# A change to a kernel

A Trainium2 kernel in raw Bass. Each change is traced through the code before it is run; then its result is given, and at the end why.

## The inputs

From the reference program:

~~~python
D_MODEL = 1024
BATCH = 1
SEQ = 512
DEPTH = 1
GRID_W = 64
CTX_LEN = 256
NA_HEADS = 8
NA_HEAD_DIM = 64
NA_WIDTH = NA_HEADS * NA_HEAD_DIM
NA_KH = 8
NA_KW = 16
NA_QB_W = 16
NA_KB_W = NA_QB_W + NA_KW
NA_NCB = GRID_W // NA_QB_W
HG_HEADS = 4
HG_DK = 128
HG_WIDTH = HG_HEADS * HG_DK
HG_CHUNK = 64
MIX_WIDTH = NA_WIDTH + HG_WIDTH
IN_COLS = 3 * NA_WIDTH + 5 * HG_WIDTH
PEER_HEADS = 8
PEER_NKEYS = 128
PEER_EXPERTS = PEER_NKEYS * PEER_NKEYS
PEER_TOPK = 16
PEER_DQ = 256
PEER_BLOCK = 128
N_MOD = 6
EPS = 1e-6
DEPTH_2 = 2
BLOCK = 128
RET_HEADS = 4
RET_DIM = 128
SB_HEADS = 8
SB_DIM = 64
DIFF_HEADS = 8
DIFF_DIM = 64
REL_BUCKETS = 32
REL_MAX_DIST = 128
D_FF = 2816
CONV_W = 3
ALPHA = (2 * DEPTH_2) ** 0.25
BETA = (8 * DEPTH_2) ** -0.25
LN_EPS = 1e-5
ROPE_BASE = 10000.0
RET_W = RET_HEADS * RET_DIM
SB_W = SB_HEADS * SB_DIM
EVEN_IN = 4 * RET_W + 3 * SB_W
EVEN_SPLITS = [RET_W, 2 * RET_W, 3 * RET_W, 4 * RET_W, 4 * RET_W + SB_W, 4 * RET_W + 2 * SB_W]
def setup_inputs(seed=0):
    out = dict(first_inputs(seed))
    for name, value in second_inputs(seed + 1).items():
        if name != "x":
            out[name + "_2"] = value
    return out
def setup_inputs(seed=0):
    import zlib
    import numpy as np
    out = dict(_drawn_inputs(seed))
    spreads = {}
    factors = {'b_mod': 4.555,
     'norm1': 4.495,
     'norm2': 13.128,
     'na_rpb': 8.0,
     'hg_lb': 4.556,
     'hg_norm': 5.717,
     'lam_q1_2': 8.0,
     'lam_k1_2': 8.0,
     'lam_q2_2': 42.44,
     'lam_k2_2': 33.528,
     'subln_g_2': 27.516,
     'conv_b_2': 6.339}
    for name, (base, spread) in spreads.items():
        noise = np.random.default_rng([zlib.crc32(name.encode()), seed]).standard_normal(out[name].shape)
        drawn = base * np.exp(spread * noise) if base else spread * noise
        out[name] = jnp.asarray(drawn.astype(out[name].dtype))
    for name, factor in factors.items():
        out[name] = (out[name] * factor).astype(out[name].dtype)
    return out
~~~

## The kernel

This version passes the check below. Parts that the changes do not touch are left out, as marked.

~~~python
from contextlib import ExitStack
import concourse.bass as bass
import numpy as np
from concourse import mybir
F32 = mybir.dt.float32
F32R = mybir.dt.float32r
U32 = mybir.dt.uint32
U8 = mybir.dt.uint8
ALU = mybir.AluOpType
ACT = mybir.ActivationFunctionType
AX = mybir.AxisListType
P = 128
D = 1024
KT = D // P
S = 512
# ... lines 16 to 18 left out
NCB = GRID_W // QB
# ... lines 20 to 23 left out
PEER_HEADS, NKEYS, TOPK = 8, 128, 16
SLOTS = PEER_HEADS * TOPK
TT = S // P
RET_HEADS, SB_HEADS, DIFF_HEADS = 4, 8, 8
# ... lines 28 to 66 left out
NORM_FROM = {name: KT * j for j, name in enumerate(("h1", "hc", "h2", "x2", "x3", "x4", "x5", "out"))}
# ... lines 68 to 75 left out
def build(nc, t):
    ctx = ExitStack()
    place = {}
    with ctx:
# ... lines 80 to 88 left out
        def sem(name):
            return ctx.enter_context(nc.semaphore(name))
        RING = sb("RING", [P, NSLOT, BLK * P])
        RHI = sb("RHI", [P, NSLOT, BLK * P], F32R)
        XL, XC = sb("XL", [P, KT, S]), sb("XC", [P, KT, C])
        HL, HC = sb("HL", [P, KT, S]), sb("HC", [P, KT, C])
# ... lines 95 to 101 left out
        STAT = sb("STAT", [P, S])
# ... lines 103 to 105 left out
        PS = ctx.enter_context(nc.psum_tensor("PS", [P, 8 * 512], F32))
        PEER_UV = nc.dram_tensor("peer_uv", (NKEYS * NKEYS, 2 * D), F32, kind="Internal").ap()
        def bank(b, a=0, n=512):
            return PS[:, b * 512 + a:b * 512 + a + n]
        def ar(a, n):
            return AR[:, a:a + n]
# ... lines 112 to 114 left out
        s_in = sem("inputs_landed")
        w_landed = [sem(f"chunk_landed{j}") for j in range(NSLOT)]
        chunk_used = sem("chunk_used")
        phase = sem("phase_done")
        dve_step, act_step, pool_step = sem("vector_step"), sem("scalar_step"), sem("gpsimd_step")
        w_high, w_split = sem("chunk_high_parts"), sem("chunk_split")
        x_split = sem("activations_split")
        norm_out = sem("norm_out")
        s_out = sem("output_written")
        def barrier(eng, n):
            eng.drain().then_inc(phase, 1)
            eng.wait_ge(phase, 4 * n)
# ... lines 127 to 153 left out
        VW = ar(12288, 4096).rearrange("p (a b) -> p a b", a=4)
        VC = ar(16384, 1024).rearrange("p (a b) -> p a b", a=4)
        MIX = ar(23552, 4096).rearrange("p (a b) -> p a b", a=8)
        EW = ar(27648, 3072)
        SQ = ar(0, 6144)
        def parts_at(a, n=KT):
            return over("AR", F32R, [P, n, S], a)
# ... lines 161 to 164 left out
        FACTS = (parts_at(0, FT), parts_at(FT * S, FT))
        SB_CONST = over("AR", F32R, [P, 3, P])
        SBW = 1280
        SBS = [[over("AR", F32R, [P, SBW], 512 + SBW * (2 * j + x)) for x in range(2)] for j in range(2)]
        STRIPS = [[over(n, F32R, [P, 4, S], a) for n, a in x] for x in ((("XC", 0), ("HC", 0)),
                                                                        (("AR", 12288), ("AR", 14336)))]
        FULL = ar(FT * S, FT * S).rearrange("p (a b) -> p a b", a=FT)
        def rotary(eng, steps, src, dst, tmp):
            x1, x2 = (src.rearrange("p (n x) s -> p x n s", x=2)[:, x] for x in range(2))
            y1, y2 = (dst.rearrange("p (n x) s -> p x n s", x=2)[:, x] for x in range(2))
            cos, sin = (c.unsqueeze(1).to_broadcast([P, 2, S]) for c in (COS, SIN))
# ... lines 176 to 187 left out
        HLF, HCF, XCF = (x[:].rearrange("p k s -> p (k s)") for x in (HL, HC, XC))
        BT = EW.rearrange("p (h k m) -> p h k m", h=NA_HEADS, k=NA_KH)
        HM = HLF[:, 3072:3584].bitcast(U8)
        MROWS = [ar(8192, 512), EW[:, 2048:2560], STAT[:]]
# ... lines 192 to 195 left out
        NP_ = [HLF[:, 512 * j:512 * j + 512] for j in range(4)]
        NPT = [HLF[:, 2048 + 512 * j:2560 + 512 * j] for j in range(2)]
        NBM = [HCF[:, 256 * j:256 * j + 256] for j in range(4)]
        NA_STEPS = NA_HEADS // 2 * NCB
        HALVES = [slice(0, 64), slice(64, P)]
        NEGMAX, ROWSUM, ROWINV = (SMALL[:, 32 * j:32 * j + 32] for j in range(3))
        B = HLF[:, 0:3072]
        QE, AT, QK = [ar(0, 2048), ar(2048, 2048)], [ar(4096, 2048), ar(6144, 2048)], ar(8192, 2048)
        SS = [x.rearrange("p (h n v) -> p h n v", h=HG_HEADS, n=TT) for x in (XCF, HCF)]
# ... lines 205 to 220 left out
        IDX = XCF[:, 0:512].bitcast(U32)
        GATE, RAW, GA = XCF[:, 512:1024], XCF[:, 1024:1536], XCF[:, 1536:2048]
        ROWS_UV = [ar(4096 + 2 * D * j, 2 * D) for j in range(6)] + [
            RHI_F[:, 2 * j:2 * j + 2, :].rearrange("p a b -> p (a b)") for j in range(2)]
        WEIGHT = HCF[:, 1152:1664]
        NDIAG = 8
        DIAG = HCF[:, 128:128 + NDIAG * P].rearrange("p (a b) -> p a b", a=NDIAG)
        PO = HLF.rearrange("p (a b) -> p a b", a=TT)
        four = lambda a: ar(a, 2048).rearrange("p (a b) -> p a b", a=4)
        RQ, RK, RG, SBQ, SBK, RV, SV, RQR, RKR = (four(2048 * j) for j in range(9))
        COS, SIN = ar(18432, 512), ar(18944, 512)
        DECAY = four(19456)
        PAST, NPAST, NTRI, NONE = (ar(21504 + 128 * j, 128) for j in range(4))
        SDEC = NP_
# ... lines 235 to 241 stand in the diff
        DQH = over("AR", F32R, [P, KT, S], 24576)
        DKH = [over("AR", F32R, [P, S], 28672 + S * h)[:] for h in range(4)] + [
            over("HL", F32R, [P, S], 3072 + S * h)[:] for h in range(2)] + [
            over("AR", F32R, [P, S], 16384 + S * h)[:] for h in (6, 7)]
        DLATE = 6
        MIX3S = parts_at(16384), parts_at(20480)
        DO = eight(20480)
        DV = ar(8192, 4096).rearrange("p (a b) -> p a b", a=TT)
        DP = [[x[:, a + 512 * r:a + 512 * r + 512] for r in range(2)] for x, a in ((HLF, 0), (HLF, 1024), (AR, 16384))]
        DWT = [HLF[:, 2048 + 512 * j:2560 + 512 * j] for j in range(2)]
        DNM, DRS, DRI = SMALL[:, 0:64], SMALL[:, 64:128], SMALL[:, 128:192]
        LAMS, NLAM, SUBG = SMALL[:, 192:198], SMALL[:, 198:199], SMALL[:, 199:200]
        DSS = DROOT = SMALL[:, 200:232]
        DJUNK = [STAT[:, P * j:P * j + P] for j in range(TT)]
        DBY_POOL = 7
        s_bt, s_hm, masks_ready = sem("bias_table_landed"), sem("level_masks_landed"), sem("level_masks_ready")
        s_keys, s_even, s_strip = sem("keys_landed"), sem("even_tables_landed"), sem("strips_landed")
        cs_ready, mod_ready = sem("silu_c_ready"), sem("modulation_ready")
        rows_clear, mod_rows, mod_turned = sem("modulation_rows_clear"), sem("modulation_rows"), sem("modulation_turned")
        ctx_sq, ctx_sum, ctx_root, ctx_scaled = sem("ctx_sq"), sem("ctx_sum"), sem("ctx_root"), sem("ctx_scaled")
        n1 = {"use": 0, **{k: sem(f"n1_{k}") for k in ("sq", "sum", "root", "scaled")}}
        rms_sems = {k: sem(f"rms_{k}") for k in ("res", "sq", "sum", "root", "scaled")}
        n2, nf = ({"use": j, **rms_sems} for j in range(2))
        ln_sems = {k: sem(f"ln_{k}") for k in ("res", "sq", "sum", "root", "scaled", "mean", "dev")}
        ln = [{"use": j, **ln_sems} for j in range(4)]
        def after(eng, s, key, n, per):
            eng.wait_ge(s[key], s["use"] * per + n)
        v_turned, eye_ready = sem("v_turned"), sem("eye_ready")
        proj = [sem(f"proj{j}_evacuated") for j in range(3)]
        na = {k: sem(f"na_{k}") for k in ("bias", "s", "max", "exp", "p", "t", "pt", "av", "o", "inv")}
        lb_ready = sem("lower_bound_ready")
        hg_sems = {k: sem(f"hg_{k}") for k in ("f", "lf", "ready", "qe", "at", "d", "e", "qk", "a", "p", "kd", "kt",
                                               "kz", "u")}
        hg = [{"use": d, **hg_sems} for d in range(2)]
        ho = {k: sem(f"ho_{k}") for k in ("o", "sq", "sum", "root")}
        wq_evac, ht_full, ht_evac = sem("wq_evacuated"), sem("ht_full"), sem("ht_evacuated")
        pk_s, pk_sc, pk_top, pk_exp, pk_idx = (sem(f"pk_{k}") for k in ("s", "sc", "top", "exp", "idx"))
        uv_copied, uv_copied_late = sem("peer_uv_copied"), sem("peer_uv_copied_late")
        row_landed = [sem(f"row_landed{j}") for j in range(NROW)]
        row_used, dotted = sem("rows_used"), sem("rows_dotted")
# ... lines 282 to 287 stand in the diff
        up_sems = {k: sem(f"up_{k}") for k in ("c", "half", "evac", "sg", "full", "high", "act", "down")}
        up = [{"use": l, **up_sems} for l in range(2)]
        df = {k: sem(f"df_{k}") for k in ("lam", "lams", "lame", "late", "s", "max", "exp", "w", "t", "wt", "av", "o",
                                          "squares", "root", "scaled", "scaled_last", "turned")}
        dv_evac = sem("dv_evacuated")
        def copy_rows(eng, i, done):
            rows, x = slice(COPY_ROWS * (i // 2), COPY_ROWS * (i // 2 + 1)), i % 2
            eng.dma_start(PEER_UV[rows, D * x:D * x + D], t[("peer_u", "peer_v")[x]][rows]).then_inc(done, 16)
        nc_block = ctx.enter_context(nc.Block())
        @nc_block.sync
        def _(sp):
            sp.dma_start(XL[:], t["xl"]).then_inc(s_in, 16)
            sp.dma_start(PAR[:], t["par"]).then_inc(s_in, 16)
            sp.dma_start(XC[:], t["xc"]).then_inc(s_in, 16)
# ... lines 302 to 317 left out
        def _(pool):
# ... lines 319 to 323 left out
            pool.dma_start(XCF, t["level_masks"]).then_inc(s_hm, 16)
            pool.wait_ge(s_bt, 16)
            for i in range(2 * NA_STEPS):
                pair, b = divmod(i // 2, NCB)
                h = 2 * pair + i % 2
# ... lines 329 to 337 left out
            pool.tensor_copy(HM, XCF).then_inc(masks_ready, 1)
            pool.memset(MROWS[2], 0.0).then_inc(phase, 1)
            pool.wait_ge(phase, 4 * 3)
            for d in range(2):
                s = hg[d]
                pool.memset(AT[d], 0.0).then_inc(s["at"], 1)
                after(pool, s, "ready", 1, 1)
                for y in range(14):
# ... lines 346 to 349 left out
                    ev = EW[:, 1024 * half:1024 * half + 1024].rearrange("p (n m) -> p n m", m=2 * m)
                    lo, hi = slice(0, m), slice(m, 2 * m)
# ... lines 352 to 354 left out
                    pool.tensor_tensor(ev[:, :, qs], bv[:, :, qs], ref, ALU.subtract)
                    pool.tensor_tensor(ev[:, :, ks], ref, bv[:, :, ks], ALU.subtract).then_inc(s["d"], 1)
                after(pool, s, "qk", 14, 14)
                bu, last = B.rearrange("p (u s) -> p u s", u=24), (P - 1 if d == 0 else 0)
                pool.tensor_tensor(EW.rearrange("p (u s) -> p u s", u=24),
# ... lines 360 to 369 left out
            pool.wait_ge(pk_s, 16)
            for i, (tt, lo, hi) in enumerate(PARTS):
                pool.wait_ge(pk_idx, i + 1)
                for j in range(lo, hi):
                    n = SLOTS * tt + j
                    if n >= NROW:
                        pool.wait_ge(row_used, n - NROW + 1)
                    pool.indirect_dma_start(ROWS_UV[n % NROW], None, PEER_UV,
                                            bass.IndirectOffsetOnAxis(ap=IDX[:, n:n + 1], axis=0)
                                            ).then_inc(row_landed[n % NROW], 16)
            barrier(pool, 8)
            for dst, name in ((COS, "cos"), (SIN, "sin"), (ar(19456, 2048), "decay"), (ar(21504, 512), "sb_masks")):
                pool.dma_start(dst, t[name]).then_inc(s_even, 16)
            barrier(pool, 9)
# ... lines 384 to 390 stand in the diff
            for h in range(DBY_POOL):
                pool.wait_ge(df["root"], h + 1)
                for ib in range(TT):
                    o = DO[:, h, P * ib:P * ib + P]
                    ins = pool.tensor_scalar(o, o, DROOT[:, TT * h + ib:TT * h + ib + 1], None, ALU.mult)
                ins.then_inc(df["scaled"], 1)
            for n in range(16, 18):
                barrier(pool, n)
        @nc_block.tensor
        def _(pe):
            def split(name, k):
                pe.wait_ge(x_split, SPLIT_FROM[name] + k + 1)
            def parts(c, k):
                return part(RHI, c, P * k, P), part(RLO, c, P * k, P)
            def tile(xs, k, cols=slice(None)):
                return [x[:, k, cols] for x in xs]
            def tiles(c, n, xs, name, to, free, base=0, xs2=None, to2=None, follow=None, lead=None):
# ... lines 408 to 410 left out
                for k in range(KT if together else 0):
# ... lines 412 to 414 left out
                    for i in range(together):
                        mm = three_passes(to(i), parts(c + i, k), tile(xs, k), pe, k == 0, k == KT - 1)
# ... lines 417 to 420 left out
                for i in range(together, n):
# ... lines 422 to 428 left out
                    for k in range(KT):
                        mm = three_passes(to(b), parts(c + i, k), tile(xs, k), pe, k == 0, k == KT - 1)
# ... lines 431 to 440 left out
            def token_tiles(c, stationary, first, free, base):
                if free is not None:
                    pe.wait_ge(free, base)
                for j in range(4):
                    pe.wait_ge(w_split, nth_split(c + j) + 1)
                    for i, (xs, cols) in enumerate(stationary):
                        for x in range(2):
                            k = 2 * j + x
                            w = [part(ring, c + j, 512 * x, 512) for ring in (RHI, RLO)]
                            mm = three_passes(bank(first + i), tile(xs, k, cols), w, pe, k == 0, k == KT - 1)
                    mm.then_inc(chunk_used, 1)
                return base + len(stationary)
            def token_columns(n):
                return slice(P * n, P * n + P)
            def total(b, src, ready, n=S, piece=None):
                for k in range(KT):
                    if piece is not None:
                        pe.wait_ge(ready, piece * (k + 1))
                    mm = pe.matmul(bank(b, 0, n), ONES[:], src[:, k, :], start=(k == 0), stop=(k == KT - 1))
# ... lines 460 to 473 left out
            def modulation(c, i, b):
                weights(pe, c + i)
                for k in range(KT):
                    mm = pe.matmul(row_of(bank(b), i), CS[:, 2 * k:2 * k + 2], part(RING, c + i, P * k, P),
                                   start=(k == 0), stop=(k == KT - 1), skip_group_check=True)
# ... lines 479 to 509 left out
            for i in range(10):
                pe.wait_ge(free, b - 2)
                src, n = (VW, i) if i < 8 else (VC, i - 8)
                for a in range(4):
                    mm = pe.transpose(bank(b % 3, P * a, P), src[:, a, token_columns(n)], IDN[:])
# ... lines 515 to 524 left out
            def na_scores(t):
                pair, b = divmod(t, NCB)
# ... lines 527 to 529 left out
                for x, r in enumerate(HALVES):
                    pe.matmul(bank(2 * (t % 2) + x, 256, 256), QT[r, pair, P * b:P * b + P], KC[r, pair, :],
                              start=True, stop=True)
                for x, r in enumerate(HALVES):
                    win = KL[r, pair, :].rearrange("p (r w) -> p r w", r=ROWS)[:, :, KC0[b]:KC0[b] + KB]
                    pe.matmul(bank(2 * (t % 2) + x, 0, 256), QT[r, pair, P * b:P * b + P], win, start=True, stop=False)
# ... lines 536 to 546 left out
            def na_values(t):
                pair, b = divmod(t, NCB)
# ... lines 549 to 551 left out
                for j, w in enumerate((2 * b, 2 * b + 1, 8, 9)):
                    for x, r in enumerate(HALVES):
                        mm = pe.matmul(bank(6 + t % 2, 0, P)[r, :], V[:, w, 64 * (2 * pair + x):64 * (2 * pair + x) + 64],
                                       NPT[x][:, P * j:P * j + P], start=(j == 0), stop=(j == 3), skip_group_check=True)
                mm.then_inc(na["av"], 1)
# ... lines 557 to 571 left out
            for d in range(2):
# ... lines 573 to 590 left out
                for b in range(6):
                    for j in range(4):
                        a = 512 * b + P * j
                        mm = pe.transpose(PS[:, a:a + P], EW[:, a:a + P], IDN[:])
# ... lines 595 to 612 left out
            for h in range(HG_HEADS):
                pe.wait_ge(ho["sq"], h + 1)
                pe.matmul(bank((4, 5, 1, 0)[h]), ONES[:], HLF[:, 2048 + 512 * h:2560 + 512 * h], start=True,
# ... lines 616 to 624 left out
            def turn_tokens(i):
                tt, half = divmod(i, 2)
# ... lines 627 to 657 left out
                if k >= 3:
                    after(pe, nf, "res", k - 2, KT)
                for tt in range(TT):
                    mm = pe.transpose(bank(k % 3, P * tt, P), PO[:, tt, P * k:P * k + P], IDN[:])
                mm.then_inc(po_t, 1)
            for k in range(KT):
                rms(nf)(k)
            passing(pe, 9)
            keep_clock(5, 13)
            free = proj[1]
            b = 0
            for name in ("rq", "rk", "rg", "sq", "sk"):
                b = tiles(FIRST[name], 4, X2S, "x2", main, free, b)
            for name, first in (("rv", 4), ("sv", 0)):
# ... lines 672 to 700 stand in the diff
            for h in range(RET_HEADS):
                pe.wait_ge(rt["sq"], h + 1)
                pe.matmul(bank(4 + h), ONES[:], RSQ[:, h, :], start=True, stop=True).then_inc(rt["var"], 1)
            keep_clock(0, 12)
            barrier(pe, 11)
# ... lines 706 to 719 stand in the diff
                b = 3 * (h % 2)
                npast, ntri, none = (SB_CONST[:, n, :] for n in range(3))
                def add(bb, at, n, lhs, a):
                    for x in SBS[h % 2]:
                        mm = pe.matmul(bank(b + bb, at, n), lhs, x[:, a:a + n], start=False, stop=True,
                                       skip_group_check=True)
                    return mm
                pe.matmul(bank(b, 0, 512), IDN_R[:], npast.unsqueeze(1).to_broadcast([P, 4, P]), start=False, stop=True,
                          skip_group_check=True)
                add(0, 0, 512, ntri, 0)
                add(1, 0, 384, ntri, 512)
                add(2, 0, 384, ntri, 896)
                add(1, 0, 384, none, 128)
                add(1, 128, 256, none, 896)
                add(1, 256, 128, none, 1152)
# ... lines 735 to 750 stand in the diff
                if h + 1 < SB_HEADS:
# ... lines 752 to 761 stand in the diff
            variance(ln[0])
            passing(pe, 13)
            keep_clock(5, 15)
            def ffn(l):
                u, c0 = up[l], FIRST[f"up{l}"]
                pe.wait_ge(w_split, nth_split(c0 + 2) + 1)
                pe.wait_ge(u["evac"], 2 * FT * l + 3)
                for k in range(KT):
                    split(("x3", "x5")[l], k)
                    for j in range(3):
                        mm = three_passes(bank(j), parts(c0 + j, k), tile(XFS, k), pe, k == 0, k == KT - 1)
                        if k == KT - 1:
                            mm.then_inc(chunk_used, 1)
                weights_up(pe, u, c0, 0, 3)
# ... lines 776 to 821 left out
            def df_scores(i):
                h, ib = divmod(i, TT)
# ... lines 824 to 828 left out
                q, k = slice(P * ib, P * ib + P), slice(0, n)
                to = [bank(2 * (i % 2) + x, 0, n) for x in range(2)]
                for x in range(2):
                    for m, y in enumerate(STRIPS):
                        pe.matmul(to[x], IDN_R[:], y[h // 4][:, h % 4, S - n:S], start=(m == 0), stop=False)
                for a, b, last in ((DQH[:, h], DKH[h], False), (DQH[:, h], DKL[:, h], False), (DQL[:, h], DKH[h], True)):
                    for x in range(2):
                        r = slice(64 * x, 64 * x + 64)
                        mm = pe.matmul(to[x], a[r, q], b[r, k], start=False, stop=last)
# ... lines 838 to 845 left out
            def df_values(i):
                h, ib = divmod(i, TT)
# ... lines 848 to 855 left out
                mm.then_inc(df["av"], 1)
# ... lines 857 to 865 left out
            def turn_head(h):
# ... lines 867 to 876 left out
                mm.then_inc(df["turned"], 1)
# ... lines 878 to 888 left out
        def _(act):
# ... lines 890 to 892 left out
            def root(out, src, scale, eps):
                steps.done(act.activation(out, src, ACT.Ln, scale=scale, bias=par(eps)))
                steps.wait()
                return act.activation(out, out, ACT.Exp, scale=-0.5)
            def rms(s, gain, shift, to):
                act.preload_act_table_set(LN_EXP)
                for k in range(KT):
                    after(act, s, "res", k + 1, KT)
                    act.activation(ar(S * k, S), XL[:, k, :], ACT.Square).then_inc(s["sq"], 1)
                after(act, s, "sum", 1, 1)
                root(STAT[:], bank(6), 1.0 / D, "eps").then_inc(s["root"], 1)
                scale(s, gain, shift, to)
            def scale(s, gain, shift, to):
                for k in range(KT):
                    after(act, s, "scaled", k + 1, KT)
                    act.activation(to[:, k, :], HL[:, k, :], ACT.Identity, scale=gain(k), bias=shift(k)).then_inc(norm_out, 1)
            def layer_norm(s, g, b):
                act.preload_act_table_set(LN_EXP)
                for k in range(KT):
                    after(act, s, "dev", k + 1, KT)
                    act.activation(ar(S * k, S), HL[:, k, :], ACT.Square).then_inc(s["sq"], 1)
# ... lines 914 to 916 left out
            def evacuate_rows(n, c, b):
                act.wait_ge(rows_clear, (1, 2, 2)[n])
                for q in range(4):
                    chunk(c + 4 * q + 3)
                    rows = slice(32 * q, 32 * q + 2)
# ... lines 922 to 924 left out
            act.activation(SQ[:, 4096:6144], XCF, ACT.Square).then_inc(ctx_sq, 1)
# ... lines 926 to 969 left out
            for d, name in enumerate(("zf", "zb")):
# ... lines 971 to 984 left out
            for t in range(NA_STEPS + 2):
                if t >= 2:
                    for x in range(2):
                        act.wait_ge(na["t"], 2 * t + x - 3)
                        if t >= 3:
                            act.wait_ge(na["av"], t - 2)
                        act.activation(NPT[x], bank(4 + x), ACT.Copy).then_inc(na["pt"], 1)
                if t < NA_STEPS:
                    for x in range(2):
# ... lines 994 to 997 left out
                        act.activation(NP_[i % 4], bank(2 * (t % 2) + x), ACT.Exp, bias=NEGMAX[:, i:i + 1],
                                       accum_out=ROWSUM[:, i:i + 1]).then_inc(na["exp"], 1)
            barrier(act, 3)
            for d in range(2):
# ... lines 1002 to 1006 left out
                act.activation(EW, EW, ACT.Ln).then_inc(s["lf"], 1)
                after(act, s, "ready", 1, 1)
                act.activation(QE[d], B[:, 0:2048], ACT.Exp).then_inc(s["qe"], 1)
                last = P - 1 if d == 0 else 0
                act.activation(EB[d].unsqueeze(2), B.rearrange("p (u s) -> p u s", u=24)[:, :, last:last + 1],
                               ACT.Exp).then_inc(s["qe"], 1)
                for y in range(14):
                    after(act, s, "d", y + 1, 15)
                    e = EW[:, 1024 * (y % 2):1024 * (y % 2) + 1024]
                    act.activation(e, e, ACT.Exp).then_inc(s["e"], 1)
                after(act, s, "d", 15, 15)
                act.activation(EW, EW, ACT.Exp).then_inc(s["e"], 1)
# ... lines 1019 to 1023 left out
            for h in range(HG_HEADS):
                act.wait_ge(ho["o"], h + 1)
                act.activation(HLF[:, 512 * h:512 * h + 512], bank(h), ACT.Copy)
                act.activation(HLF[:, 2048 + 512 * h:2560 + 512 * h], bank(h), ACT.Square).then_inc(ho["sq"], 1)
            for h in range(HG_HEADS):
                act.wait_ge(ho["sum"], h + 1)
                root(EW[:, 512 * h:512 * h + 512], bank((4, 5, 1, 0)[h]), 1.0 / P, "eps").then_inc(ho["root"], 1)
# ... lines 1031 to 1035 left out
            for i in range(16 + 2):
# ... lines 1037 to 1041 left out
                if i >= 2:
                    q = i - 2
                    if q < 2 * TT:
                        tt, half = divmod(q, 2)
# ... lines 1046 to 1050 left out
            def top_exp(i):
                lo, hi = PARTS[i][1:]
                act.wait_ge(pk_top, i + 1)
                act.activation(EXPV[:, lo:hi], EXPV[:, lo:hi], ACT.Exp).then_inc(pk_exp, 1)
            top_exp(0)
            for tt in range(TT):
                for j in range(0, SLOTS, 2):
# ... lines 1058 to 1060 left out
                    for i, (tile_of, lo, hi) in enumerate(PARTS):
# ... lines 1062 to 1079 left out
            rms(nf, lambda k: par("norm_f")[:, k:k + 1], lambda k: 0.0, XL)
            barrier(act, 9)
            free = proj[1]
            b = 0
            for name, dst, func, by in (("rq", RQ, ACT.Copy, 1.0), ("rk", RK, ACT.Copy, 1.0), ("rg", RG, ACT.Silu, 1.0),
                                        ("sq", SBQ, ACT.Copy, 0.125), ("sk", SBK, ACT.Copy, 1.0)):
                for i in range(4):
                    chunk(FIRST[name] + i)
                    act.activation(dst[:, i, :], bank(b % 3), func, scale=by).then_inc(free, 1)
                    b += 1
            for name, dst, first in (("rv", RV, 4), ("sv", SV, 0)):
                chunk(FIRST[name] + 3)
                for i in range(TT):
                    act.activation(dst[:, i, :], bank(first + i), ACT.Copy).then_inc(free, 1)
# ... lines 1094 to 1100 stand in the diff
                act.activation(RSQ[:, h, :], RO[:, h, :], ACT.Square).then_inc(rt["sq"], 1)
            for h in range(RET_HEADS):
                act.wait_ge(rt["var"], h + 1)
                root(RST[:, h, :], bank(4 + h), 1.0 / P, "ln_eps").then_inc(rt["root"], 1)
            barrier(act, 11)
            wide = lambda a: PS[:, a * 512:(a + 2) * 512].rearrange("p (n s) -> p n s", n=2)[:, :, 0:384]
# ... lines 1107 to 1116 stand in the diff
                    act.wait_ge(st["read"], h - 1)
                x = SBL[h % 2]
                act.activation(x[:, 0:512], bank(3 * (h % 2)), ACT.Abs)
                steps.done(act.activation(tail(x), wide(3 * (h % 2) + 1), ACT.Abs))
                steps.wait()
                steps.done(act.activation(x, x, ACT.Exp, scale=-1.0))
                steps.wait()
                act.activation(x, x, ACT.Ln, bias=par("one")).then_inc(st["l"], 1)
                if h >= 1:
                    sb_exp(h - 1)
            sb_exp(SB_HEADS - 1)
            barrier(act, 12)
            def ln_params(name, l):
                a = PCOL[name][0] + KT * l
                return PAR[:, a:a + KT]
            def ffn(l):
                u, cw, cb = up[l], PCOL["conv_w"][0] + 3 * 2 * FT * l, PCOL["conv_b"][0] + 2 * FT * l
                c0 = FIRST[f"up{l}"]
                def pair(g, j):
# ... lines 1136 to 1145 left out
                with act.Fori(0, 2 * FT // BLK) as g:
                    for j in range(4):
                        pair(g, j)
                for j in range(2 * FT % BLK // 2):
                    pair(2 * FT // BLK, j)
# ... lines 1151 to 1163 left out
            act.activation(LAMS[:, 2:4], bank(7, 0, 2), ACT.Exp).then_inc(df["lame"], 1)
# ... lines 1165 to 1168 left out
            for i in range(n_df + 4):
                if i < n_df:
# ... lines 1171 to 1174 left out
                    for x in range(2):
                        act.activation(DP[i % 3][x][:, 0:n], bank(2 * (i % 2) + x, 0, n), ACT.Exp,
                                       bias=DNM[:, 2 * i + x:2 * i + x + 1],
                                       accum_out=DRS[:, 2 * i + x:2 * i + x + 1]).then_inc(df["exp"], 1)
                if 2 <= i < n_df + 2:
# ... lines 1180 to 1182 left out
                    if k >= 2:
                        act.wait_ge(df["av"], k - 1)
                    act.activation(DWT[k % 2][:, 0:n], bank(4 + k % 2, 0, n), ACT.Copy).then_inc(df["wt"], 1)
                if i >= 4:
                    k = i - 4
                    act.wait_ge(df["av"], k + 1)
# ... lines 1189 to 1199 left out
        def _(dve):
# ... lines 1201 to 1215 left out
            def split_tile(x, hi, lo, to, n=1):
                steps.done(dve.tensor_copy(hi, x))
                steps.wait()
                dve.tensor_tensor(lo, x, hi.bitcast(F32), ALU.subtract).then_inc(to, n)
# ... lines 1220 to 1222 left out
            def split_mix(*which):
                for k in which or range(KT):
                    split_tile(MIX[:, k, :], MIXS[0][:, k, :], MIXS[1][:, k, :], x_split)
            def finish(s, src, name, x, parts):
                after(dve, s, "root", 1, 1)
                for k in range(KT + 2):
                    if k < KT:
                        dve.tensor_tensor(HL[:, k, :], src[:, k, :], STAT[:], ALU.mult).then_inc(s["scaled"], 1)
# ... lines 1231 to 1270 left out
            for t in range(NA_STEPS + 3):
# ... lines 1272 to 1284 left out
                if t >= 3:
                    pair, b = divmod(t - 3, NCB)
                    dve.wait_ge(na["av"], t - 2)
                    dve.tensor_copy(MIX[:, pair, :].rearrange("p (r w) -> p r w", r=ROWS)[:, :, QB * b:QB * b + QB],
# ... lines 1289 to 1296 left out
            for d in range(2):
# ... lines 1298 to 1305 left out
                dve.tensor_scalar(EW, Z[d], LN_MIN, None, ALU.max).then_inc(s["f"], 1)
                after(dve, s, "lf", 1, 1)
                turn = (lambda x: x) if d == 0 else (lambda x: x[:, ::-1])
                for u in range(24):
                    dve.tensor_tensor_scan(turn(B[:, P * u:P * u + P]), ONES[:], turn(EW[:, P * u:P * u + P]), 0.0,
# ... lines 1311 to 1314 left out
                after(dve, s, "at", 1, 1)
# ... lines 1316 to 1322 left out
                for y in range(14):
                    m, a = 1 << (y // 2), 1024 * (y % 2)
                    view = lambda x: x[:, a:a + 1024].rearrange("p (n m) -> p n m", m=2 * m)
                    lo, hi = slice(0, m), slice(m, 2 * m)
# ... lines 1327 to 1329 left out
                    dve.tensor_tensor(view(QK)[:, :, qs], view(EW)[:, :, qs], view(HQ)[:, :, qs], ALU.mult)
                    dve.tensor_tensor(view(QK)[:, :, ks], view(EW)[:, :, ks], view(Z[d])[:, :, ks],
# ... lines 1332 to 1335 left out
                dve.tensor_tensor(EW, EW, Z[d], ALU.mult).then_inc(s["kd"], 1)
# ... lines 1337 to 1349 left out
            for h in range(HG_HEADS):
                o, r = HLF[:, 512 * h:512 * h + 512], EW[:, 512 * h:512 * h + 512]
# ... lines 1352 to 1354 left out
                dve.scalar_tensor_tensor(MIX[:, 4 + h, :], o, par("hg_norm")[:, h:h + 1], G[:, h, :], ALU.mult, ALU.mult)
# ... lines 1356 to 1402 left out
            def best_pairs(i, between):
# ... lines 1404 to 1407 left out
                heads, cols = range(h0, h1), slice(lo, hi)
                both = slice(2 * lo, 2 * hi)
# ... lines 1410 to 1433 left out
                by_head = lambda x: x[:, cols].rearrange("p (h k) -> p h k", k=TOPK)
# ... lines 1435 to 1437 left out
                steps.done(dve.tensor_scalar(POSH[:, cols], POS[:, cols], 4, None, ALU.logical_shift_right))
                steps.done(dve.tensor_scalar(POSL[:, cols], POS[:, cols], 15, None, ALU.bitwise_and))
                steps.wait()
                steps.done(dve.tensor_copy(POSHF[:, cols], POSH[:, cols]))
                steps.done(dve.tensor_copy(POSLF[:, cols], POSL[:, cols]))
# ... lines 1443 to 1445 left out
                for e, rank in ((eq, POSHF), (eq2, POSLF)):
                    steps.done(dve.tensor_tensor(e.rearrange("p (n a) -> p n a", a=TOPK),
                                                 rank[:, cols].unsqueeze(2).to_broadcast([P, n, TOPK]), ranks, ALU.is_equal))
                    between(2)
                steps.wait()
                for x, e in enumerate((eq, eq2)):
                    ev = e.rearrange("p (h k a) -> p h k a", k=TOPK, a=TOPK)
                    steps.done(dve.tensor_tensor(ev, ev, keys[:, :, x, :].unsqueeze(2).to_broadcast(grid), ALU.mult))
                    between(2)
                steps.wait()
                for e, sel in ((eq, SEL1), (eq2, SEL2)):
                    steps.done(dve.tensor_reduce(sel[:, cols], e.rearrange("p (n a) -> p n a", a=TOPK), AX.X, ALU.add))
                    between(2)
                steps.wait()
                one = slice(SLOTS * tt + lo, SLOTS * tt + hi)
                dve.scalar_tensor_tensor(IDX[:, one], SEL1[:, cols], float(NKEYS), SEL2[:, cols], ALU.mult,
# ... lines 1462 to 1488 left out
                dve.wait_ge(po_t, k + 1)
                dve.scalar_tensor_tensor(XL[:, k, :], bank(k % 3), MOD[:, 40 + k, 0:1], XL[:, k, :], ALU.mult,
                                         ALU.add).then_inc(nf["res"], 1)
            first_chunks("rq")
            normed(nf, "x2", XL, X2S)
            barrier(dve, 9)
            chunks("rq", ahead)
            for name in ("rk", "rg"):
                chunks(name)
            dve.wait_ge(s_even, 64)
            dve.wait_ge(proj[1], 4)
            rotary(dve, steps, RQ, RQR, XCF)
            for name in ("sq", "sk", "rv", "sv"):
# ... lines 1502 to 1513 stand in the diff
                                         ).then_inc(rt["dev"], 1)
            for h in range(RET_HEADS):
                dve.wait_ge(rt["root"], h + 1)
                steps.done(dve.tensor_tensor(RO[:, h, :], RO[:, h, :], RST[:, h, :], ALU.mult))
                steps.wait()
                dve.tensor_tensor(MIX[:, h, :], RO[:, h, :], RG[:, h, :], ALU.mult)
            barrier(dve, 11)
# ... lines 1521 to 1530 stand in the diff
                steps.done(dve.scalar_tensor_tensor(x[:, 0:512], bank(3 * (h % 2)), 0.0, l[:, 0:512], ALU.max, ALU.add))
                steps.done(dve.scalar_tensor_tensor(tail(x), wide(3 * (h % 2) + 1), 0.0, tail(l), ALU.max, ALU.add))
                steps.wait()
                diag = x[:, 0:512].rearrange("p (n s) -> p n s", n=4)
                dve.tensor_tensor(diag, diag, PAST.unsqueeze(1).to_broadcast([P, 4, P]), ALU.mult).then_inc(st["read"], 1)
                dve.wait_ge(st["read"], h + 1)
# ... lines 1537 to 1545 stand in the diff
                    while split < min(tile_end(k) + ahead + 1, n_chunks):
                        split_chunk(c + split)
                        split += 1
                    ready(k)
                    dve.scalar_tensor_tensor(XL[:, k, :], XL[:, k, :], ALPHA, bank(k % 3), ALU.mult, ALU.add
                                             ).then_inc(s["res"], 1)
                layer_norm(s, *norm)
            def mix_out(name, s, *norm):
                c = FIRST[name]
                residual(s, c, KT, ahead, lambda k: k, lambda k: dve.wait_ge(chunk_used, c + k + 1), *norm)
            def ffn(l, *norm):
                u, cw, c0 = up[l], PCOL["conv_w"][0] + 3 * 2 * FT * l, FIRST[f"up{l}"]
                def pair(g, j):
                    for x in (2 * j, 2 * j + 1):
                        split_chunk(c0 + x + ahead, g, BLK)
                        dve.wait_ge(u["c"], g * BLK + (2 * FT * l + x + 1))
                        dve.scalar_tensor_tensor(HL[:, x, 1:S], bank(x % 4, 0, S - 1),
                                                 PAR[:, bass.ds(g * BLK + (cw + 2 * FT + x), 1)], HL[:, x, 1:S],
                                                 ALU.mult, ALU.add).then_inc(u["half"], 1)
                        dve.wait_ge(u["half"], g * BLK + (2 * FT * l + x + 1))
                        dve.scalar_tensor_tensor(HL[:, x, 2:S], bank(x % 4, 0, S - 2),
                                                 PAR[:, bass.ds(g * BLK + (cw + x), 1)], HL[:, x, 2:S],
# ... lines 1568 to 1575 left out
                with dve.Fori(0, 2 * FT // BLK) as g:
                    for j in range(4):
                        pair(g, j)
                for j in range(2 * FT % BLK // 2):
                    pair(2 * FT // BLK, j)
# ... lines 1581 to 1655 left out
            for h in range(DIFF_HEADS):
                hi, lo = (x[:, h, :] for x in MIX3S)
                dve.wait_ge(df["turned"], h + 1)
# ... lines 1659 to 1675 left out
def constants():
# ... lines 1677 to 1697 left out
    ang = (np.arange(S, dtype=f)[None, :] * inv[:, None]).astype(f)
    t["cos"], t["sin"] = (np.tile(g(ang).astype(f), (2, 1)) for g in (np.cos, np.sin))
    log_g = np.log(1.0 - 2.0 ** (-5.0 - np.arange(RET_HEADS)))
    rel = np.arange(S)[None, :] - i[:, None]
# ... lines 1702 to 1706 left out
    dist = i[:, None] + S - P - np.arange(S)[None, :]
# ... lines 1708 to 1712 left out
def layout(a):
# ... lines 1714 to 1737 left out
    for j, name in enumerate(("lam_q1_2", "lam_k1_2", "lam_q2_2", "lam_k2_2")):
# ... lines 1739 to 1752 left out
    return {"wstream": np.concatenate([stream[n] for n, _ in SECTIONS]),
# ... lines 1754 to 1758 left out
            "decay": k["decay"].reshape(P, RET_HEADS, S),
            **{n: k[n] for n in ("ident", "ones", "level_masks", "cos", "sin", "sb_masks")}}
def kernel(**inputs):
# ... lines 1762 to 1768 left out
    t["out"] = nc.dram_tensor("out_x", (P, KT, S), F32, kind="ExternalOutput").ap()
    build(nc, t)
    r = run_bass_kernel_spmd(nc, [arrays], core_ids=[0])
    return r.results[0]["out_x"].transpose(2, 1, 0).reshape(1, S, D)
~~~

## The check

Each version is built for the chip and then run in the instruction-level simulator with its race detector on. The run must end, and the outputs must be finite and agree with the reference within bounds. A version can fail by a data race, a semaphore race, a deadlock, NaN or inf, wrong values, a read of memory that it has not written, or a refusal by the build. The simulator fills memory that was never written with NaN and refuses most reads of bytes that still belong to an earlier tile. The race detector takes semaphore waits and drains, with what follows from them, as order. Queue order serves between TensorE's matmuls and transposes, except in the row-tile case below; on another engine it does not order a compute instruction's write after an earlier compute instruction's read, whatever the distance. It also counts as data races, when nothing orders them, two engines on one PSUM bank and 32-partition quadrant, reads included; two matmuls from different row tiles of one tiling mode into one bank and quadrant; and two Pool instructions in which different Q7 cores both read or both write the same 16 partitions, the cores being counted from each operand's start partition. A wait on an engine's compute instruction covers its earlier compute instructions. Most reads of SBUF or PSUM bytes last written under another tensor's name are refused, padding included.

## Change 1, to the kernel above

~~~diff
--- before.py
+++ after.py
@@ -235,7 +235,10 @@
         RO = EW[:, 0:2048].rearrange("p (a b) -> p a b", a=4)
         RSQ = HLF[:, 0:2048].rearrange("p (a b) -> p a b", a=4)
         RST = HLF[:, 2048:4096].rearrange("p (a b) -> p a b", a=4)
-        SBL, SBP, SBA = [HLF[:, 0:SBW], EW[:, 0:SBW]], [HLF[:, SBW:2 * SBW], EW[:, SBW:2 * SBW]], HLF[:, 2 * SBW:3 * SBW]
+        SBL, SBP = [HLF[:, 0:SBW], EW[:, 0:SBW]], [HLF[:, SBW:2 * SBW], EW[:, SBW:2 * SBW]]
+        SBA = [HLF[:, 2 * SBW:3 * SBW], ar(14336, SBW), ar(14336 + SBW, SBW)]
+        SBQ_TURNED, SBK_TURNED = (x.rearrange("p (a b) -> p a b", a=4) for x in (XCF, HCF))
+        RT_BANKS = [(0, 1), (2, 7)]
         eight = lambda a: ar(a, 4096).rearrange("p (a b) -> p a b", a=8)
         DQL, DKL = over("AR", F32R, [P, KT, S], 0), over("AR", F32R, [P, KT, S], 4096)
         DK, STRIP = eight(4096), eight(12288)
@@ -282,6 +285,7 @@
         gelu, weight_ready, gate_ready = sem("gelu"), sem("weight_ready"), sem("gate_ready")
         diag_ready, po_evac, po_t = sem("diag_ready"), sem("po_evacuated"), sem("po_transposed")
         strip_split = sem("strips_split")
+        sb_turned = sem("stick_breaking_halves_turned")
         rt = {k: sem(f"rt_{k}") for k in ("s", "d", "av", "o", "sum", "dev", "sq", "var", "root")}
         sb_const = sem("sb_constants_ready")
         st = {k: sem(f"sb_{k}") for k in ("z", "l", "read", "sp", "w", "a", "o", "ev")}
@@ -384,7 +388,11 @@
             pool.wait_ge(proj[1], 8)
             pool.wait_ge(s_even, 64)
             rotary(pool, steps, RK, RKR, HCF)
-            for n in range(10, 15):
+            barrier(pool, 10)
+            for src, turned in ((SBQ, SBQ_TURNED), (SBK, SBK_TURNED)):
+                for r, to in zip(HALVES, HALVES[::-1]):
+                    pool.dma_start(turned[to], src[r]).then_inc(sb_turned, 16)
+            for n in range(11, 15):
                 barrier(pool, n)
             pool.dma_start(STRIP, t["strips"]).then_inc(s_strip, 16)
             barrier(pool, 15)
@@ -672,29 +680,33 @@
                 b = token_tiles(FIRST[name], [(X2S, token_columns(n)) for n in range(TT)], first, free, b)
             keep_clock(7, 8)
             barrier(pe, 10)
-            def rt_scores(i):
-                h, j = divmod(i, TT)
-                r = slice(64 * (h % 2), 64 * (h % 2) + 64)
-                if i >= 3:
-                    pe.wait_ge(rt["d"], i - 2)
+            def rt_scores(t):
+                pair, j = divmod(t, TT)
+                if t >= 2:
+                    pe.wait_ge(rt["d"], 2 * t - 2)
                 for x in range(2):
-                    a = 2 * (h // 2) + x
-                    mm = pe.matmul(bank(i % 3, 0, S - P * j), RKR[r, a, P * j:P * j + P], RQR[r, a, P * j:S],
-                                   start=(x == 0), stop=(x == 1))
-                mm.then_inc(rt["s"], 1)
-            def rt_values(i):
-                h, j = divmod(i, TT)
-                pe.wait_ge(rt["d"], i + 1)
-                if j == 0 and h >= 2:
-                    pe.wait_ge(rt["o"], h - 1)
-                pe.matmul(bank(3 + h % 2, P * j, S - P * j), RV[:, j, P * h:P * h + P], SDEC[i % 3][:, 0:S - P * j],
-                          start=(j == 0), stop=(j == TT - 1), skip_group_check=True).then_inc(rt["av"], 1)
-            n_rt = RET_HEADS * TT
-            for i in range(n_rt + 2):
-                if i < n_rt:
-                    rt_scores(i)
-                if i >= 2:
-                    rt_values(i - 2)
+                    a = 2 * pair + x
+                    for y, r in enumerate(HALVES):
+                        mm = pe.matmul(bank(RT_BANKS[t % 2][y], 0, S - P * j), RKR[r, a, P * j:P * j + P],
+                                       RQR[r, a, P * j:S], start=(x == 0), stop=(x == 1))
+                        if x == 1:
+                            mm.then_inc(rt["s"], 1)
+            def rt_values(t):
+                pair, j = divmod(t, TT)
+                for y in range(2):
+                    h = 2 * pair + y
+                    pe.wait_ge(rt["d"], 2 * t + y + 1)
+                    if j == 0 and pair == 1:
+                        pe.wait_ge(rt["o"], y + 1)
+                    pe.matmul(bank(3 + y, P * j, S - P * j), RV[:, j, P * h:P * h + P],
+                              SDEC[(2 * t + y) % 4][:, 0:S - P * j], start=(j == 0), stop=(j == TT - 1),
+                              skip_group_check=True).then_inc(rt["av"], 1)
+            rt_steps = RET_HEADS // 2 * TT
+            for t in range(rt_steps + 1):
+                if t < rt_steps:
+                    rt_scores(t)
+                if t >= 1:
+                    rt_values(t - 1)
             pe.wait_ge(rt["o"], RET_HEADS)
             for h in range(RET_HEADS):
                 pe.matmul(bank(h), ONES[:], RO[:, h, :], start=True, stop=True).then_inc(rt["sum"], 1)
@@ -706,14 +718,22 @@
             def sb_scores(h):
                 if h >= 2:
                     pe.wait_ge(st["a"], h - 1)
-                r, a, b = slice(64 * (h % 2), 64 * (h % 2) + 64), h // 2, 3 * (h % 2)
-                for j in range(4):
-                    pe.matmul(bank(b, P * j, P), SBK[r, a, P * j:P * j + P], SBQ[r, a, P * j:P * j + P],
-                              start=(j == 0), stop=True, skip_group_check=True)
-                for j, bb, at in ((0, b + 1, 0), (1, b + 2, 0), (2, b + 2, 256)):
-                    mm = pe.matmul(bank(bb, at, S - P * (j + 1)), SBK[r, a, P * j:P * j + P],
-                                   SBQ[r, a, P * (j + 1):S], start=(at == 0), stop=True, skip_group_check=True)
-                mm.then_inc(st["z"], 1)
+                if h == 0:
+                    pe.wait_ge(sb_turned, 64)
+                a, b = h // 2, 3 * (h % 2)
+                own, other = HALVES[h % 2], HALVES[1 - h % 2]
+                def score(j, k, q, r, bb, at, cols, start):
+                    return pe.matmul(bank(bb, at, cols.stop - cols.start), k[r, a, P * j:P * j + P], q[r, a, cols],
+                                     start=start, stop=True, skip_group_check=True)
+                def diagonal(j):
+                    score(j, SBK_TURNED, SBQ_TURNED, other, b, P * j, slice(P * j, P * j + P), j == 0)
+                score(1, SBK, SBQ, own, b + 2, 0, slice(256, S), True)
+                diagonal(0)
+                score(0, SBK, SBQ, own, b + 1, 0, slice(128, S), True)
+                diagonal(1)
+                diagonal(2)
+                diagonal(3)
+                score(2, SBK, SBQ, own, b + 2, 256, slice(384, S), False).then_inc(st["z"], 1)
             def sb_weights(h):
                 pe.wait_ge(sb_const, 1)
                 pe.wait_ge(st["sp"], h + 1)
@@ -735,16 +755,17 @@
                 add(2, 0, 256, none, 256)
                 add(2, 128, 128, none, 1152)
                 add(2, 256, 128, none, 384).then_inc(st["w"], 1)
-            def sb_values(h):
-                pe.wait_ge(st["a"], h + 1)
-                if h >= 2:
-                    pe.wait_ge(st["ev"], h - 1)
-                r = slice(64 * (h % 2), 64 * (h % 2) + 64)
+            def sb_values(p):
+                pe.wait_ge(st["a"], 2 * p + 2)
+                if p >= 2:
+                    pe.wait_ge(st["ev"], p - 1)
                 for n, (j, at, a, w) in enumerate(((0, 0, 0, 128), (0, 128, 512, 384), (1, 128, 128, 128),
                                                    (1, 256, 896, 256), (2, 256, 256, 128), (2, 384, 1152, 128),
                                                    (3, 384, 384, 128))):
-                    mm = pe.matmul(bank(6 + h % 2, at, w)[r, :], SV[:, j, 64 * h:64 * h + 64], SBA[:, a:a + w],
-                                   start=(n == 0), stop=(n == 6), skip_group_check=True)
+                    for y, r in enumerate(HALVES):
+                        h = 2 * p + y
+                        mm = pe.matmul(bank(6 + p % 2, at, w)[r, :], SV[:, j, 64 * h:64 * h + 64], SBA[h % 3][:, a:a + w],
+                                       start=(n == 0), stop=(n == 6), skip_group_check=True)
                 mm.then_inc(st["o"], 1)
             sb_scores(0)
             for h in range(SB_HEADS):
@@ -752,10 +773,10 @@
                     sb_scores(h + 1)
                 if h == 0:
                     keep_clock(7, 18)
-                if h >= 1:
-                    sb_values(h - 1)
                 sb_weights(h)
-            sb_values(SB_HEADS - 1)
+                if h >= 2 and h % 2 == 0:
+                    sb_values(h // 2 - 1)
+            sb_values(SB_HEADS // 2 - 1)
             barrier(pe, 12)
             keep_clock(5, 28)
             tiles(FIRST["out_e"], KT, MIXS, "mix2", main, ln[0], follow=mean(ln[0]))
@@ -1094,7 +1115,7 @@
             barrier(act, 10)
             act.preload_act_table_set(LN_EXP)
             for h in range(RET_HEADS):
-                act.wait_ge(rt["av"], TT * (h + 1))
+                act.wait_ge(rt["av"], 2 * TT * (h // 2) + 2 * TT - 1 + h % 2)
                 act.activation(RO[:, h, :], bank(3 + h % 2), ACT.Copy).then_inc(rt["o"], 1)
             for h in range(RET_HEADS):
                 act.wait_ge(rt["dev"], h + 1)
@@ -1107,10 +1128,10 @@
             tail = lambda x: x[:, 512:SBW].rearrange("p (n s) -> p n s", n=2)
             def sb_exp(h):
                 act.wait_ge(st["w"], h + 1)
-                if h >= 1:
-                    act.wait_ge(st["o"], h)
-                act.activation(SBA[:, 0:512], bank(3 * (h % 2)), ACT.Exp)
-                act.activation(tail(SBA), wide(3 * (h % 2) + 1), ACT.Exp).then_inc(st["a"], 1)
+                if h >= 3:
+                    act.wait_ge(st["o"], (h - 1) // 2)
+                act.activation(SBA[h % 3][:, 0:512], bank(3 * (h % 2)), ACT.Exp)
+                act.activation(tail(SBA[h % 3]), wide(3 * (h % 2) + 1), ACT.Exp).then_inc(st["a"], 1)
             for h in range(SB_HEADS):
                 act.wait_ge(st["z"], h + 1)
                 if h >= 2:
@@ -1502,12 +1523,13 @@
                 chunks(name)
             barrier(dve, 10)
             for i in range(RET_HEADS * TT):
-                h, j = divmod(i, TT)
-                n = S - P * j
+                pair, j = divmod(i // 2, TT)
+                h, n = 2 * pair + i % 2, S - P * j
                 dve.wait_ge(rt["s"], i + 1)
-                if i >= 3:
-                    dve.wait_ge(rt["av"], i - 2)
-                dve.tensor_tensor(SDEC[i % 3][:, 0:n], bank(i % 3, 0, n), DECAY[:, h, 0:n], ALU.mult).then_inc(rt["d"], 1)
+                if i >= 4:
+                    dve.wait_ge(rt["av"], i - 3)
+                dve.tensor_tensor(SDEC[i % 4][:, 0:n], bank(RT_BANKS[i // 2 % 2][i % 2], 0, n), DECAY[:, h, 0:n],
+                                  ALU.mult).then_inc(rt["d"], 1)
             for h in range(RET_HEADS):
                 dve.wait_ge(rt["sum"], h + 1)
                 dve.scalar_tensor_tensor(RO[:, h, :], bank(h), -1.0 / P, RO[:, h, :], ALU.mult, ALU.add
@@ -1521,10 +1543,9 @@
             wide = lambda a: PS[:, a * 512:(a + 2) * 512].rearrange("p (n s) -> p n s", n=2)[:, :, 0:384]
             tail = lambda x: x[:, 512:SBW].rearrange("p (n s) -> p n s", n=2)
             dve.tensor_copy(SB_CONST[:], ar(21504 + P, 3 * P).rearrange("p (n s) -> p n s", n=3)).then_inc(sb_const, 1)
-            def sb_out(h):
-                r = slice(64 * (h % 2), 64 * (h % 2) + 64)
-                dve.wait_ge(st["o"], h + 1)
-                dve.tensor_copy(MIX[r, 4 + h // 2, :], bank(6 + h % 2)[r, :]).then_inc(st["ev"], 1)
+            def sb_out(p):
+                dve.wait_ge(st["o"], p + 1)
+                dve.tensor_copy(MIX[:, 4 + p, :], bank(6 + p % 2)).then_inc(st["ev"], 1)
             for h in range(SB_HEADS):
                 x, l = SBP[h % 2], SBL[h % 2]
                 dve.wait_ge(st["l"], h + 1)
@@ -1537,9 +1558,9 @@
                 if h >= 2:
                     dve.wait_ge(st["w"], h - 1)
                 split_tile(x, SBS[h % 2][0][:], SBS[h % 2][1][:], st["sp"])
-                if h >= 1:
-                    sb_out(h - 1)
-            sb_out(SB_HEADS - 1)
+                if h >= 3 and h % 2 == 1:
+                    sb_out((h - 3) // 2)
+            sb_out(SB_HEADS // 2 - 1)
             barrier(dve, 12)
             def residual(s, c, n_chunks, split, tile_end, ready, *norm):
                 for k in range(KT):
~~~

### Trace

1. Hunks in order.
- Views: `SBA` becomes three buffers (HLF 2560:3840, AR 14336:15616, AR 15616:16896). `SBQ_TURNED` lies on XC and `SBK_TURNED` on HC. `RT_BANKS` is (0,1),(2,7).
- One new semaphore, `sb_turned`.
- Pool: after barrier 10, four SBUF-to-SBUF DMAs, then barriers 11 to 14.
- PE retention: pairs of heads, score banks 0, 1, 2, 7, values in 3 and 4, `SDEC` four deep.
- PE `sb_scores`: diagonals from the turned copies, the rest from the originals.
- PE `sb_values(p)`: a head pair into bank 6+p%2; its call moves after `sb_weights`.
- ACT: new `av` threshold, and `sb_exp` waits on `o` by pair.
- DVE: the retention loop by pairs, and `sb_out(p)`.

2. Retention scores. Step t=0 writes bank 0 from rows 0-63 and bank 1 from rows 64-127; t=1 writes banks 2 and 7 likewise. Could two row tiles meet in one bank? `RT_BANKS[t % 2][y]` ties y to the bank, so each bank sees a single half. Both x passes of a y go to the same bank, with start at x=0. `rt["s"]` rises at x==1, y=0 then y=1, giving 2t+y+1; DVE waits `i + 1` with i=2t+y, reading the bank of `i // 2 % 2`, `i % 2`. These match.

3. Bank reuse. `pe.wait_ge(rt["d"], 2 * t - 2)`: t=2 needs 2 (i=0,1, step 0); t=7 needs 12 (steps through 5). Each is exactly the earlier user of the same banks. Bank 7 held `keep_clock(7, 8)`, which precedes barrier 10. Its later user, the variance of head 3 in bank 4+3, follows `rt["o"]` 4, and so follows all `av` and hence all `d`.

4. `SDEC[i % 4]`: NP_ has four pieces, HLF 0:2048. DVE waits `av >= i - 3` for i>=4: i=4 needs 1, i=15 needs 12, each time the matmul that read the slot. PE's value order is t then y, so `av` counts i. The buffers stay clear of RSQ, whose write comes after `dev`, hence after `sum` and every `o`.

5. Retention evacuation. ACT's thresholds are 7, 8, 15, 16. Head 0's last tile is t=3, y=0, the 7th `av`; head 1's is the 8th; heads 2 and 3 are the 15th and 16th. Before pair 1 overwrites bank 3+y at t=4, PE waits `o >= y + 1`. ACT needs only `av` to reach 7 and 8, and those matmuls precede t=4 values in PE's queue, so there is no cycle. Decay: h=2·pair+y on DVE, and RV uses the same h.

6. The turned copies. Who writes XC and HC before the DMA? The rotations use XCF on DVE and HCF on Pool as scratch. Both end before barrier 10, where each engine drains and waits on `phase`. ACT's evacuations into SBQ and SBK are also before that barrier. The DMAs then fill partitions 64-127 from 0-63 and the reverse, all 2048 columns, written under XC and HC and read under those names through XCF and HCF. Dtype is F32 on both sides, so no cast arises.

7. Does PE read them in time? `if h == 0: pe.wait_ge(sb_turned, 64)`, and 4×16=64 is the full total. The Trainium skill's DMA page warns that partial counts on a shared semaphore prove nothing; only the full sum is awaited here. Source bytes SBQ 6144:8192 and SBK 8192:10240: SBS ends at 512+4×1280=5632, so nothing written in this phase touches them. The printed later write to XC/HC is STRIPS, whose source DMA follows barrier 14.

8. Row tiles in `sb_scores`. Head 0: diagonals from rows 64-127 into bank 0, the rest from rows 0-63 into banks 1 and 2. Head 1: bank 3 from rows 0-63, banks 4 and 5 from rows 64-127. Head 2 repeats head 0's pairing in the same banks. So no bank receives two row tiles of 64 rows. `sb_weights` uses all 128 rows, another mode, and is separated by semaphore chains through ACT and DVE.

9. Values and bits. `turned[to] = src[r]`, so head 0's data sits in the other half, as `other` expects. Bank b: diagonal 0 carries start, then 1, 2, 3 fall on clear bits. Bank b+1: one start over 384 columns. Bank b+2: score 1 (start, columns 0:256) comes before score 2 (no start, 256:384). The PSUM page's rule that `first_mm` clears the bank is respected, because the starter is always issued first in its bank. The last instruction raises `z`; the check says such a wait covers earlier ones, and the TensorE page says matmuls complete in program order.

10. `SBA` space. AR 14336:16896 was RQR and the head of RKR, last read before barrier 11. SV ends at 14336 and the constants begin at 21504. ACT writes columns 0:512 and the tail 2×384, the full 1280, under AR, before PE reads them under AR. MIXS's offset is left out, but no split of MIX appears in the printed DVE lines before barrier 12.

11. `SBA[h % 3]` reuse. Head 3 overwrites head 0's buffer and waits `o` 1 (pair 0). Head 4 over head 1: (4-1)//2=1. Head 5 over head 2 (pair 1): 2. Head 6 over head 3: 2. Head 7 over head 4 (pair 2): 3. All are exact.

12. Deadlock by trips. PE at h=2: scores(3) needs a=2, which is `sb_exp(1)` in ACT's iteration 2, needing w=2 from PE's h=1 trip; then weights(2), then values(0) with a=2, giving o=1. ACT's iteration 4 runs `sb_exp(3)`, needing o=1 and w=4: available. PE at h=4: scores(5) needs a=4, weights(4) needs sp=5, values(1) gives o=2. ACT's `sb_exp(5)` needs o=2, already given. PE at h=6: values(2) needs a=6 and ev=1; DVE's `sb_out(0)` ran in its h=3 trip with o=1. DVE's h=5 and h=7 trips wait o=2 and o=3, which PE issues at h=4 and h=6, after needing only sp=5 and sp=7. Since `sp` is raised before `sb_out` in each trip, no loop forms. End: values(3) needs a=8 and ev=2; `sb_exp(7)` needs w=8, o=3; `sb_out(3)` needs o=4. It terminates.

13. `sb_values(p)`. Outputs are partitions 0-63 and 64-127 of one bank with K=128: different column tiles, the same row span, which the PSUM page permits. Each half's n=0 start clears only its own quadrants. Bank 6 reuse at p=2 waits `ev` 1; bank 7 at p=3 waits `ev` 2. `keep_clock(7, 18)` precedes the first use of bank 7. DVE copies all 128 partitions into MIX row 4+p, equal to 4+h//2 for both halves.

14. Remaining: the Pool barrier count is unchanged (10, then 11-14). The DMAs need no wait from a later phase, so the barriers are not held up. One added semaphore, against the 256 on the core, of which some are reserved, cannot be totalled with lines hidden.

15. Weighing. No fault was met. The riskiest new access is PE's read of the turned halves, closed by `pe.wait_ge(sb_turned, 64)` and barrier 10. Next is the three-deep SBA, closed by `act.wait_ge(st["o"], (h - 1) // 2)`. Residual doubt lies in hidden lines that might use XC or HC between barriers 10 and 12. The forecast is a pass.

Verdict before the run: it passes the check (chance of passing: 88 in 100).

### Result

The version passed the check. It also gave the right result on a Trainium2 chip.

## Why change 1 passed

A near version failed with a data race:

~~~text
PsumBankConflict: PSUM bank conflict (core 0): PE WRITE(PS) and the earlier PE WRITE(PS) both use PSUM bank 2, partitions 0-31, and nothing orders them: the earlier instruction is PE instruction #5046 and engine PE is only synchronized with PE instructions through #5045. PSUM collision: two Tensor Engine matmuls from different row tiles (stationary operands at SBUF partitions 0 and 64, tiling mode 64x128) write the same PSUM bank quadrant (partitions 0-127 and 0-127) without ordering. The PE array runs different row tiles of one tiling mode concurrently; on trn2 this is NRT error 1004 (PSUM_COLLISION) at 4 or more fp32 columns per matmul and silently wrong sums at 1-2 columns.
[cut]
~~~

From that version to this one:

~~~diff
--- before.py
+++ after.py
@@ -730,9 +730,9 @@
                 score(1, SBK, SBQ, own, b + 2, 0, slice(256, S), True)
                 diagonal(0)
+                score(0, SBK, SBQ, own, b + 1, 0, slice(128, S), True)
                 diagonal(1)
-                score(0, SBK, SBQ, own, b + 1, 0, slice(128, S), True)
                 diagonal(2)
                 diagonal(3)
-                score(2, SBK_TURNED, SBQ_TURNED, other, b + 2, 256, slice(384, S), False).then_inc(st["z"], 1)
+                score(2, SBK, SBQ, own, b + 2, 256, slice(384, S), False).then_inc(st["z"], 1)
             def sb_weights(h):
                 pe.wait_ge(sb_const, 1)
~~~

The weakest place is bank `b + 2` in `sb_scores`, which two matmuls share: `score(1, ...)` starts it in columns 0:256 and `score(2, ...)` fills 256:384 with no start. Both take `SBK, SBQ, own`, so one 64-row half feeds the bank. Only the diagonals use the turned copies, and they have bank `b` to themselves. The line that keeps this right is `score(2, SBK, SBQ, own, b + 2, 256, slice(384, S), False)`.

In the near version that call read `SBK_TURNED, SBQ_TURNED, other`. For even heads `score(1)` came from rows 0-63 and `score(2)` from rows 64-127, both into bank 2. The message reports bank 2 with stationary operands at partitions 0 and 64. It names no source lines, but in `sb_scores` only this pair brings both halves into bank 2. The swapped order of `diagonal(1)` and `score(0)` gives neither bank a second half.

The deciding rule is that different row tiles of one tiling mode may not write one bank and quadrant unordered. It is in the message, and the PSUM page agrees: queue order does not serve across row tiles, and disjoint columns do not help. Before change 1 a head took all its scores from one `r`, so its banks never mixed halves. The chip run here supports the passing version; no chip run of the near version is shown.

The trace in hindsight. The forecast was right. Step 8 decided it: by head and bank it found diagonals from one half, banks `b + 1` and `b + 2` from the other, which is exactly what the near version broke. Step 9 added the start order within `b + 2`. 

Recounted and agreeing: `av` thresholds 7, 8, 15, 16; `o` waits 1, 1, 2, 2, 3 for heads 3 to 7; `sb_turned` 4×16 = 64; SBS ending at 5632; `SBA` at 14336:16896.

Step 10 on MIXS, step 14 on the semaphore total and step 15 on hidden uses of XC or HC rested on left-out lines; the pass shows no fault there.

To carry over. When score matmuls are split between the two 64-row halves so that they can run at once, list for each PSUM bank which half every unordered writer reads: disjoint columns of one bank do not make two row tiles safe.
